# A change to a kernel

A Trainium2 kernel in raw Bass. Each change is traced through the code before it is run; then its result is given, and at the end why.

## The inputs

From the reference program:

~~~python
D_MODEL = 2048
BATCH = 1
SEQ = 256
DEPTH = 1
CHUNK = 64
D_MIX = D_MODEL
D_A = D_MIX // 2
D_B = D_MIX // 4
D_C = D_MIX - D_A - D_B
CONV_A = 3
GMLP_BLOCK = 128
HEADS_B = 4
HEAD_DIM_B = D_B // HEADS_B
CONV_C = 31
D_IN = 3 * D_A + 2 * D_B + 2 * D_C
N_EXPERTS = 32
N_GROUPS = 8
EXPERTS_PER_GROUP = N_EXPERTS // N_GROUPS
TOP_K = 2
D_EXPERT = D_MODEL // 4
MOE_BLOCK = 256
LN_EPS = 1e-5
DEEPNORM_ALPHA = (2 * DEPTH) ** 0.25
DEEPNORM_BETA = (8 * DEPTH) ** -0.25
kernel_name = "hybrid_conv_gmlp_conformer_grouped_moe_deepnorm"
_drawn_inputs = setup_inputs
def setup_inputs(seed: int = 0) -> dict:
    key = jax.random.key(seed)
    ks = jax.random.split(key, 24)
    L, D, E, F = DEPTH, D_MODEL, N_EXPERTS, D_EXPERT
    nrm = lambda k, shape, scale: jax.random.normal(k, shape, jnp.float32) * scale
    return {
        "x": nrm(ks[0], (BATCH, SEQ, D), 1.0),
        "ln_in_g": 1.0 + nrm(ks[1], (D,), 0.02),
        "ln_in_b": nrm(ks[2], (D,), 0.02),
        "w_in": nrm(ks[3], (L, D, D_IN), D ** -0.5),
        "conv_a": nrm(ks[4], (L, CONV_A, D_A), CONV_A ** -0.5),
        "gate_ws": nrm(ks[5], (L, HEADS_B, GMLP_BLOCK, GMLP_BLOCK), GMLP_BLOCK ** -0.5),
        "gate_bs": 1.0 + nrm(ks[6], (L, HEADS_B, GMLP_BLOCK), 0.1),
        "ln_v_g": 1.0 + nrm(ks[7], (L, D_B), 0.02),
        "ln_v_b": nrm(ks[8], (L, D_B), 0.02),
        "conv_c": nrm(ks[9], (L, CONV_C, D_C), CONV_C ** -0.5),
        "conv_c_b": nrm(ks[10], (L, D_C), 0.02),
        "ln_c_g": 1.0 + nrm(ks[11], (L, D_C), 0.02),
        "ln_c_b": nrm(ks[12], (L, D_C), 0.02),
        "w_out": nrm(ks[13], (L, D_MIX, D), DEEPNORM_BETA * D_MIX ** -0.5),
        "ln1_g": 1.0 + nrm(ks[14], (L, D), 0.02),
        "ln1_b": nrm(ks[15], (L, D), 0.02),
        "w_router": nrm(ks[16], (D, E), D ** -0.5),
        "b_router": nrm(ks[17], (E,), 0.01),
        "w1": nrm(ks[18], (L, E, D, F), D ** -0.5),
        "w3": nrm(ks[19], (L, E, D, F), D ** -0.5),
        "w2": nrm(ks[20], (L, E, F, D), DEEPNORM_BETA * F ** -0.5),
        "ln2_g": 1.0 + nrm(ks[21], (L, D), 0.02),
        "ln2_b": nrm(ks[22], (L, D), 0.02),
    }
def setup_inputs(seed=0):
    import zlib
    import numpy as np
    out = dict(_drawn_inputs(seed))
    spreads = {}
    factors = {'ln_v_g': 8.0,
     'ln_v_b': 14.447,
     'conv_c_b': 3.38,
     'ln_c_g': 13.762,
     'ln_c_b': 8.0,
     'ln2_g': 7.641,
     'ln2_b': 7.818}
    for name, (base, spread) in spreads.items():
        noise = np.random.default_rng([zlib.crc32(name.encode()), seed]).standard_normal(out[name].shape)
        drawn = base * np.exp(spread * noise) if base else spread * noise
        out[name] = __import__('jax').numpy.asarray(drawn.astype(out[name].dtype))
    for name, factor in factors.items():
        out[name] = (out[name] * factor).astype(out[name].dtype)
    return out
~~~

## The kernel

This version passes the check below. Parts that the changes do not touch are left out, as marked.

~~~python
from contextlib import ExitStack
import concourse.bass as bass
from concourse import mybir
P = 128
F32 = mybir.dt.float32
F32R = mybir.dt.float32r
I32 = mybir.dt.int32
ALU = mybir.AluOpType
ACT = mybir.ActivationFunctionType
AX_X = mybir.AxisListType.X
EPS = 1e-5
ALPHA = 2.0 ** 0.25
FAR = 1e30
def hybrid_layer(nc, x, ln_in_g, ln_in_b, w_in, conv_a, gate_ws, gate_bs, ln_v_g, ln_v_b,
                 conv_c, conv_c_b, ln_c_g, ln_c_b, w_out, ln1_g, ln1_b, w_router, b_router,
                 w1, w3, w2, ln2_g, ln2_b, out):
    _, SEQ, D = x.shape
    TT = SEQ // P
    KT = D // P
    TAPS_A, D_A = conv_a.shape[1:]
    TAPS_C, D_C = conv_c.shape[1:]
# ... lines 22 to 24 left out
    E = w_router.shape[1]
    FE = w1.shape[3]
    FT = FE // P
    CW = 512
    CT = CW // P
    NG, GE = 8, 4
    CAP = 64
    BLOCKS = SEQ // CAP
    PAIRS = E // 2
    NC = D // CW
    N_IN = w_in.shape[2] // CW
    N_OUT = NC
    N_MIX = N_IN + N_OUT
# ... lines 38 to 42 left out
    ROWS = ROW_A + 2 * TAPS_A
# ... lines 44 to 46 left out
    UNIT = 4
    UNITS = KT // UNIT
# ... lines 49 to 53 left out
    PRODUCTS = ((0, 0), (0, 1), (1, 0))
# ... lines 55 to 65 left out
    with ExitStack() as ctx:
        def sb(name, shape, dt=F32):
            return ctx.enter_context(nc.sbuf_tensor(name, shape, dt))
        def sem(name):
            return ctx.enter_context(nc.semaphore(name))
# ... lines 71 to 75 left out
        area_a = sb("area_a", [P, TT, D])
        area_b = sb("area_b", [P, TT, D])
# ... lines 78 to 80 left out
        area_d = sb("area_d", [P, KT, SEQ])
        area_g = sb("area_g", [P, 2, D])
        psum = ctx.enter_context(nc.psum_tensor("psum", [P, 8, CW], F32))
# ... lines 84 to 87 left out
        in_part = [nc.alloc_sbuf_tensor_at("in_high", [P, KT, SEQ], F32R, offset=c_at),
# ... lines 89 to 106 left out
        at = 0
# ... lines 108 to 114 left out
        ln_rows = ln_all[0:2 * KT, 0, :]
        rows = rows_all[0:ROWS, 0, :]
        ln_chan = sb("ln_chan", [P, 4, KT])
        gain = sb("gain", [P, 2, KT])
        scale1 = sb("scale1", [P, TT])
        ident = sb("ident", [P, P])
        ones = sb("ones", [P, P])
        mean_w = sb("mean_w", [P, P])
        before = sb("before", [P, P])
# ... lines 124 to 129 stand in the diff
        rstd = sb("rstd", [P, TT, 4])
        v_stats = sb("v_stats", [P, TT, 6])
        c_rstd = sb("c_rstd", [P, 2, SEQ])
        rank = sb("rank", [P, TT, (BLOCKS + 1) * E])
        gate = sb("gate", [P, TT, (BLOCKS + 1) * E])
        one_hot = sb("one_hot", [P, 2, TT, 2 * CAP])
        one_hot_t = sb("one_hot_t", [P, TT, P], F32R)
        slot_gate = sb("slot_gate", [P, 1])
        overflow = sb("overflow", [P, 1], I32)
        flat_d = area_d[:].rearrange("p k s -> p (k s)")
        y_sb = flat_d[:, 0:NC * CW].rearrange("p (b d) -> p b d", b=NC)
        y_high, y_low = (nc.alloc_sbuf_tensor_at(f"y_{name}", [P, 2, CW], F32R, offset=d_at + 4 * 2 * CW * i)
                         for i, name in enumerate(("high", "low")))
        silu_h, hidden, hidden_2, rt_2 = (flat_d[:, n * CW:(n + 1) * CW] for n in (4, 5, 6, 7))
        hidden_t = hidden_2.rearrange("p (f s) -> p f s", f=FT)
        rt = rt_2.rearrange("p (n w) -> p n w", w=TT * E)
        ln2_scale, ln2_shift = slot0[:, 0:D], slot0[:, D:2 * D]
        router_w = sb("router_w", [P, 2 * KT * E])
        w_rt, w_scaled = (router_w[:, n * KT * E:(n + 1) * KT * E].rearrange("p (k e) -> p k e", k=KT)
                          for n in range(2))
        w_sums, logit_rows = (one_hot[:, 1, t, 0:2 * E].rearrange("p (r e) -> p r e", r=2) for t in range(2))
# ... lines 151 to 156 stand in the diff
        s_small, s_ws, s_g, s_vrow, s_out = (
            sem(n) for n in ("rows_loaded", "ws_loaded", "ln_rows_loaded", "v_rows_loaded", "stored"))
        raw_loaded = [sem(f"raw_unit_loaded{i}") for i in range(UNITS)]
        s_ln, ln_turned, ln_chan_ready = sem("ln_rows_loaded_small"), sem("ln_rows_turned"), sem("ln_chan_ready")
        h_cm_ready = [sem(f"h_channel_major_ready{i}") for i in range(2)]
        first_low, in_low_pool = sem("first_low_half_ready"), sem("in_low_pool_ready")
        loaded = [sem(f"expert_half_loaded{i}") for i in range(SLOTS)]
        s_tail = sem("last_rows_loaded")
        high_ready, pool_low, dve_low = sem("high_ready"), sem("pool_low_ready"), sem("dve_low_ready")
        in_high, in_low = sem("in_high_ready"), sem("in_low_ready")
        consts = sem("consts_ready")
        units_done = sem("units_done")
        experts_done = sem("expert_units_done")
        drained = [sem(f"psum_drained{i}") for i in range(3)]
        extra_ready, extra_drained = sem("extra_ready"), sem("extra_drained")
        dve_step = sem("dve_step")
        var_ready, root_ready = sem("var_ready"), sem("root_ready")
        scale_ready, normed, stats_done = sem("norm_scale_ready"), sem("normed"), sem("stats_done")
        h0_ready, vn_ready, conv_c_step = sem("h0_ready"), sem("vn_ready"), sem("conv_c_step")
        z_ready, z_used, y_b_done = sem("z_ready"), sem("z_used"), sem("y_b_done")
        c_mean, c_sq, c_var, c_varused, c_norm, yc_done = (
            sem(n) for n in ("c_mean_ready", "c_squares_ready", "c_var_ready", "c_var_used", "c_normed", "y_c_done"))
# ... lines 179 to 184 stand in the diff
            sem(n) for n in ("logits_ready", "probs_ready", "picks_ready", "ranks_ready"))
        flag_ready = sem("flag_ready")
        onehot_ready = sem("onehot_ready")
        slot_gates_ready, slot_gates_kept = sem("slot_gates_ready"), sem("slot_gates_kept")
        y_high_ready, gates_done = sem("y_high_ready"), sem("token_gates_ready")
        gather_ready, gather_drained = sem("gather_ready"), sem("gather_drained")
        silu_ready, hidden_ready = sem("silu_ready"), sem("hidden_ready")
        ht_ready, ht_drained = sem("hidden_t_ready"), sem("hidden_t_drained")
        gt_ready, gt_drained = sem("onehot_t_ready"), sem("onehot_t_drained")
        y_ready, y_drained = sem("y_ready"), sem("y_drained")
        comb_ready, comb_added = sem("combined_ready"), sem("combined_added")
        y_out, y_out_scaled, y_out_pool = sem("y_out"), sem("y_out_scaled"), sem("y_out_pool")
        def chunk_psum(n):
            b = 2 * (n % 3)
            return psum[:, b:b + 2, :]
        def channel_psum(n):
# ... lines 201 to 206 stand in the diff
            for t in range(TT):
                sp.dma_start(area_a[:, t, :], x[0, t * P:(t + 1) * P, :]).then_inc(s_x[t], 16)
                if t == 0:
                    for r, src in enumerate((ln_in_g, ln_in_b)):
                        sp.dma_start(ln_rows[r * KT:(r + 1) * KT, :],
                                     src.rearrange("(k p) -> k p", p=P)).then_inc(s_ln, 16)
            for u in range(N_UNITS):
                n, q = divmod(u, UNITS)
                if n < N_IN:
                    src = w_in[0][:, in_cols[n]:in_cols[n] + CW]
                else:
                    src = w_out[0][:, (n - N_IN) * CW:(n - N_IN + 1) * CW]
# ... lines 219 to 264 left out
            for r in range(2):
                for m in range(N_HALVES - 2, N_HALVES):
                    at = slice(r * D, (r + 1) * D)
# ... lines 268 to 298 left out
        def _(pool):
# ... lines 300 to 314 left out
            def input_low(k):
                pool.wait_ge(in_high, TT * k + 1)
                tiles = slice(4 * k, 4 * k + 4)
                nc.gpsimd.tensor_tensor(in_part[1][:, tiles, 0:P], area_d[:, tiles, 0:P],
                                        in_part[0][:, tiles, 0:P].bitcast(F32), ALU.subtract).then_inc(in_low_pool, 1)
            input_low(0)
            for u in range(N_UNITS):
# ... lines 322 to 324 left out
                if u % UNITS < UNITS - 1:
                    pool.wait_ge(high_ready, u + 1)
                    high, low = w_part[u % SPLITS]
                    tiles = slice(0, UNIT // 2 if u == 0 else UNIT)
                    nc.gpsimd.tensor_tensor(low[:, tiles], raw_unit(u)[:, tiles], high[:, tiles].bitcast(F32),
# ... lines 330 to 336 stand in the diff
            pool.wait_ge(y_out_scaled, 1)
            nc.gpsimd.tensor_tensor(last, last, ln2_shift[:, D // 2:], ALU.add).then_inc(y_out_pool, 1)
        CONSTS = 9
        @block.tensor
        def _(pe):
            pe.wait_ge(consts, CONSTS)
            def turn_rows(ready, t):
                for g in range(KT // 4):
                    if g % 2 == 0:
                        pe.wait_ge(ready, 2 * t + g // 2 + 1)
                    for j in range(4):
                        k = 4 * g + j
                        mm = pe.transpose(psum[:, 4 * t + g, j * P:(j + 1) * P],
                                          area_b[:, t, k * P:(k + 1) * P], ident[:])
                    mm.then_inc(extra_ready, 1)
            pe.wait_ge(s_ln, 16 * 2)
            pe.transpose(psum[:, 7, 0:2 * KT], ln_rows, ident[0:2 * KT, 0:2 * KT]).then_inc(ln_turned, 1)
# ... lines 354 to 365 left out
            def channels(n):
# ... lines 367 to 369 left out
                for q in range(UNITS):
# ... lines 371 to 375 left out
                    for k in range(UNIT):
                        kk = UNIT * q + k
                        for c in range(CT):
                            for a, b in PRODUCTS:
                                mm = pe.matmul(o[:, c, :], w[a][:, k, c * P:(c + 1) * P], in_part[b][:, kk, :],
                                               start=kk == 0 and a + b == 0 and c % 2 == 0,
                                               stop=kk == KT - 1 and a == 1, skip_group_check=True)
                    mm.then_inc(units_done, 1)
            def tokens(n, after=()):
                after = dict(after)
                if n >= 3:
                    pe.wait_ge(drained[n % 3], n // 3)
                o = chunk_psum(n)
                for q in range(UNITS):
                    w = unit(UNITS * n + q)
# ... lines 391 to 402 stand in the diff
            channels(0)
            pe.wait_ge(s_small, 16 * 6)
            for c in range(CT):
                mm = pe.transpose(psum[:, 6, c * ROWS:(c + 1) * ROWS], rows[:, c * P:(c + 1) * P],
                                  ident[0:ROWS, 0:ROWS])
            pe.wait_ge(s_ln, 16 * 4)
            pe.transpose(psum[:, 6, CT * ROWS:CT * ROWS + 2 * KT], ln_rows,
                         ident[0:2 * KT, 0:2 * KT]).then_inc(extra_ready, 1)
            pe.wait_ge(s_ws, 16)
            for h in range(HEADS):
                mm = pe.transpose(psum[:, 7, h * P:(h + 1) * P], ws_raw[:, h, :], ident[:])
            mm.then_inc(extra_ready, 1)
# ... lines 415 to 420 left out
            for h in range(HEADS):
                for t in range(TT):
                    mm = pe.matmul(z[:, h, t * P:(t + 1) * P], v_tm[:, t, h * P:(h + 1) * P], ws_t[:, h, :],
# ... lines 424 to 429 left out
            for c in range(CT):
                mm = pe.matmul(psum[:, 6, 0:SEQ], mean_w[:], yc[:, c, :], start=c == 0, stop=c == CT - 1)
# ... lines 432 to 434 left out
            for c in range(CT):
                mm = pe.matmul(psum[:, 7, 0:SEQ], mean_w[:], sigm[:, c, :], start=c == 0, stop=c == CT - 1)
            mm.then_inc(c_var, 1)
# ... lines 438 to 442 left out
            def turn_sums(c):
                n = N_IN + c
                if c == 0:
                    pe.wait_ge(rows_kept, 1)
                    pe.wait_ge(c_varused, 1)
                else:
                    pe.wait_ge(r_kept, TT * c)
                for t in range(TT):
# ... lines 451 to 472 stand in the diff
                    pe.wait_ge(rows_scaled, 1)
                    pe.wait_ge(logits_fixed, 1)
                elif c >= 2:
                    pe.wait_ge(x1_ready, c - 1)
                for r in range(2):
                    one_row = ident[0:2 * NC, r * NC + c:r * NC + c + 1].to_broadcast([2 * NC, P])
                    mm = pe.matmul(psum[:, b + r, :], one_row, rows_1, start=True, stop=True)
# ... lines 480 to 491 stand in the diff
            pe.matmul(psum[:, 1, 2 * E:3 * E], ones[:], picks[:, 0:E], start=False, stop=False, skip_group_check=True)
            pe.matmul(psum[:, 1, E:3 * E], ones[:], picks, start=False, stop=True,
                      skip_group_check=True).then_inc(ranks_ready, 1)
            def gather(it, b, g):
                for j in range(4):
                    for t in range(TT):
                        mm = pe.matmul(psum[:, 2 + g % 2, j * P:(j + 1) * P],
                                       area_b[:, t, (4 * g + j) * P:(4 * g + j + 1) * P],
                                       one_hot[:, b, t, :], start=t == 0, stop=t == TT - 1)
                mm.then_inc(gather_ready, 1)
# ... lines 502 to 508 left out
            def combine(it, c):
# ... lines 510 to 515 left out
                for t in range(TT):
                    pe.matmul(psum[:, 4 + t, :], one_hot_t[:, t, :], y_high[:, c % 2, :], start=True, stop=False)
                    mm = pe.matmul(psum[:, 4 + t, :], one_hot_t[:, t, :], y_low[:, c % 2, :], start=False, stop=True)
                mm.then_inc(comb_ready, 1)
            def combine_last(c):
# ... lines 521 to 526 left out
                for t in range(TT):
                    mm = pe.matmul(psum[:, 2 * (c % 2) + t, :], one_hot_t[:, t, :].bitcast(F32), y_sb[:, c, :],
                                   start=True, stop=True)
                mm.then_inc(comb_ready, 1)
            def slot_gates(it, b):
                pe.wait_ge(gather_drained, 4 * it + 2)
                pe.wait_ge(gates_done, 1)
                for t in range(TT):
                    mm = pe.matmul(psum[:, 3, 0:2], one_hot[:, b, t, :], gate[:, t, bass.ds(2 * it, 2)],
                                   start=t == 0, stop=t == TT - 1)
                mm.then_inc(slot_gates_ready, 1)
            def step(i2, s, behind, ahead, first=False, last=False):
                it = TWO * i2 + s
                for j in range(2 * UNITS):
                    if j < UNITS:
                        pe.wait_ge(gather_drained, 4 * it + j + 1)
                    w = [half.rearrange("p (k f) -> p k f", f=CW) for half in arrived(i2, s, j)]
                    for k in range(UNIT):
                        kk = UNIT * (j % UNITS) + k
                        r = kk % (2 * UNIT)
                        for i in range(2):
                            mm = pe.matmul(psum[i * CAP:(i + 1) * CAP, j // UNITS, :],
# ... lines 549 to 582 stand in the diff
                    pe.wait_ge(comb_added, NC * it)
                if first:
                    pe.wait_ge(x1_ready, NC)
                for f in range(FT):
                    w = [half.rearrange("p (r c d) -> p r c d", r=2, c=NC) for half in arrived(i2, s, 2 * UNITS + f)]
                    if last and f == FT - 1:
                        pe.wait_ge(s_tail, 16 * 2)
                    for c in range(NC):
                        for i in range(2):
                            mm = pe.matmul(psum[i * CAP:(i + 1) * CAP, 4 + c, :],
                                           hidden_t[:, f, i * CAP:(i + 1) * CAP], w[i][:, f % 2, c, :],
                                           start=f == 0, stop=f == FT - 1)
                        if f == FT - 1:
                            mm.then_inc(y_ready, 1)
                    if f < FT - 1:
                        mm.then_inc(experts_done, 1)
# ... lines 599 to 626 left out
        def _(act):
            act.dma_start(rows[0:TAPS_C, :], conv_c[0]).then_inc(s_small, 16)
            for r, src in enumerate((conv_c_b, ln_c_g, ln_c_b)):
                act.dma_start(rows[TAPS_C + r:TAPS_C + r + 1, :], src).then_inc(s_small, 16)
            for h in range(2):
                act.dma_start(rows[ROW_A + h * TAPS_A:ROW_A + (h + 1) * TAPS_A, :],
                              conv_a[0][:, h * CW:(h + 1) * CW]).then_inc(s_small, 16)
# ... lines 634 to 636 left out
            def root(n, t):
                act.wait_ge(var_ready, n)
                act.activation(rstd[:, t, 1], rstd[:, t, 0], ACT.Sqrt).then_inc(root_ready, 1)
            def normalise_tile(t):
                act.wait_ge(scale_ready, t + 1)
                for h in range(2):
                    cols = slice(h * D // 2, (h + 1) * D // 2)
# ... lines 644 to 654 stand in the diff
            def high(u):
                act.wait_ge(raw_loaded[u % UNITS], 16 * (u // UNITS + 1))
                if u >= SPLITS:
                    act.wait_ge(units_done, u - SPLITS + 1)
                act.activation(w_part[u % SPLITS][0][:], raw_unit(u), ACT.Copy).then_inc(high_ready, 1)
            def input_plain(g):
                t, k = divmod(4 * g, KT)
                act.wait_ge(extra_ready, g + 1)
                for j in range(4):
                    ins = act.activation(area_d[:, k + j, t * P:(t + 1) * P], psum[:, g, j * P:(j + 1) * P],
                                         ACT.Identity, scale=ln_chan[:, 0, k + j:k + j + 1],
                                         bias=ln_chan[:, 1, k + j:k + j + 1])
                ins.then_inc(h_cm_ready[1], 1)
            def input_high(g):
# ... lines 669 to 671 left out
                at = slice(k, k + 4), slice(t * P, (t + 1) * P)
# ... lines 673 to 742 left out
            for u in range(1, N_UNITS):
# ... lines 744 to 750 left out
                if u == 9 * UNITS - 1:
                    act.wait_ge(c_varused, 1)
                    act.activation(c_rstd[:, 1, :], c_rstd[:, 0, :], ACT.Sqrt).then_inc(root_ready, 1)
                if u == UNITS * N_IN + 2:
                    act.wait_ge(rows_summed, 1)
                    act.activation(logit_rows, psum[:, 6, 0:2 * E].rearrange("p (r e) -> p r e", r=2),
                                   ACT.Copy).then_inc(rows_kept, 1)
                for c in range(2):
                    if u == UNITS * (N_IN + 2 + c):
                        keep_sums(c)
                n, q = divmod(u - 1, UNITS)
                if q == 0 and 1 <= n <= N_IN:
# ... lines 763 to 775 stand in the diff
                    act.wait_ge(gather_ready, 4 * it + g + 1)
                    for k in range(4 * g, 4 * g + 4):
                        ins = act.activation(gathered[:, k, :], psum[:, 2 + g % 2, k % 4 * P:(k % 4 + 1) * P],
                                             ACT.Identity, scale=gain[:, 0, k:k + 1], bias=gain[:, 1, k:k + 1])
                    ins.then_inc(gather_drained, 1)
            def keep_y_high(it, c):
                act.wait_ge(y_ready, NC * it + c + 1)
                if c >= 2:
                    act.wait_ge(comb_ready, NC * it + c - 1)
                act.activation(y_high[:, c % 2, :], psum[:, 4 + c, :], ACT.Copy).then_inc(y_high_ready, 1)
            def keep_y_last(c):
                act.wait_ge(y_ready, NC * (PAIRS - 1) + c + 1)
                act.activation(y_sb[:, c, :], psum[:, 4 + c, :], ACT.Copy).then_inc(y_drained, 1)
            def keep_slot_gates(it):
                act.wait_ge(slot_gates_ready, it + 1)
                act.activation(slot_gate[0:CAP], psum[0:CAP, 3, 0:1], ACT.Copy)
                act.activation(slot_gate[CAP:P], psum[CAP:P, 3, 1:2], ACT.Copy).then_inc(slot_gates_kept, 1)
            def step(it, behind, ahead):
                if behind:
                    keep_y_high(it - 1, 0)
                    keep_y_high(it - 1, 1)
                keep_slot_gates(it)
                keep_gathered(it, (2, 3))
                if behind:
                    keep_y_high(it - 1, 2)
                    keep_y_high(it - 1, 3)
# ... lines 802 to 814 stand in the diff
                step(it, it > 0, it < PAIRS - 1)
            for c in range(NC):
                keep_y_last(c)
            act.wait_ge(flag_ready, 1)
            more = act.value_load(overflow[0:1, 0:1], min_val=0, max_val=1)
            with act.If(more > 0):
                keep_gathered(PAIRS, (0, 1))
# ... lines 822 to 830 left out
            act.activation(area_b[:, TT - 1, D // 2:], area_a[:, TT - 1, D // 2:], ACT.Identity,
                           scale=rstd[:, TT - 1, 2:3], bias=rstd[:, TT - 1, 3:4]).then_inc(normed, 1)
        @block.vector
        def _(dve):
            v = nc.vector
            steps = [0]
            def link(ins):
                steps[0] += 1
                ins.then_inc(dve_step, 1)
                dve.wait_ge(dve_step, steps[0])
# ... lines 841 to 849 left out
            def scale_shift(ready):
                dve.wait_ge(s_g, 32)
                for t in range(TT):
                    for h in range(2):
                        cols = slice(h * D // 2, (h + 1) * D // 2)
                        dst = area_b[:, t, cols]
# ... lines 856 to 963 left out
            def conv_a_half(a):
# ... lines 965 to 970 left out
                first = CT * TAPS_A * a
                for k in range(TAPS_A):
                    for c in range(CT):
# ... lines 974 to 976 left out
                        src = gated_x[:, c, k:k + SEQ]
                        if k == 0:
                            ins = v.tensor_scalar(work[:, c, :], src, tap, None, ALU.mult)
                        else:
                            ins = v.scalar_tensor_tensor(out=work[:, c, :], in0=src, scalar=tap, in1=work[:, c, :],
                                                         op0=ALU.mult, op1=ALU.add)
                        ins.then_inc(conv_step, 1)
                dve.wait_ge(conv_step, first + CT * TAPS_A)
            def gate_a(a):
                n = N_FIRST + 3 * a + 2
                dve.wait_ge(units_done, UNITS * (n + 1))
                v.tensor_tensor(area_d[:, CT * a:CT * (a + 1), :], work, channel_psum(n),
                                ALU.mult).then_inc(drained[0], 1)
            def low_output(q):
                dve.wait_ge(in_high, TT * KT // 4 + q + 1)
                tiles = slice(4 * q, 4 * q + 4)
# ... lines 993 to 1008 stand in the diff
            glu_product()
            conv_c_taps(0, 10)
            low(3)
            v_statistics()
            conv_c_taps(10, 12)
# ... lines 1014 to 1030 left out
            dve.wait_ge(units_done, UNITS * N_IN)
            low_output(0)
            gate_a(1)
            for q in range(1, UNITS):
                low_output(q)
            low(10)
            for n in range(N_IN, N_MIX):
# ... lines 1038 to 1045 stand in the diff
            def t2(ap):
                return ap.rearrange("p (t e) -> p t e", t=TT)
            def g4(ap):
                return ap.rearrange("p (g e) -> p g e", e=GE)
            probs, sel, picks, wins, small = (rt[:, n, :] for n in (0, 1, 5, 6, 7))
            dve.wait_ge(rows_kept, 1)
            for t in range(TT):
                link(v.scalar_tensor_tensor(out=logit_bias[:, t * E:(t + 1) * E], in0=logit_rows[:, 0, :],
                                            scalar=rstd[:, t, 3:4], in1=logit_rows[:, 1, :],
# ... lines 1055 to 1061 stand in the diff
                    link(ins)
            ins.then_inc(logits_fixed, 1)
            link(v.tensor_scalar(scale1[:], rstd[:, :, 2], 1.0, None, ALU.mult))
            dve.wait_ge(probs_ready, 1)
            link(v.tensor_tensor(t2(sel), t2(probs), b_rt[:].unsqueeze(1).to_broadcast([P, TT, E]), ALU.add))
            s4 = g4(sel)
            beats = rt_2[:, 2 * TT * E:5 * TT * E].rearrange("p (g e j) -> p g e j", e=GE, j=GE - 1)
            NGT = TT * NG
            for e in range(GE):
# ... lines 1071 to 1073 left out
                if e > 0:
                    ins = v.tensor_tensor(beats[:, :, e, 0:e], s4[:, :, e:e + 1].to_broadcast([P, NGT, e]),
# ... lines 1076 to 1079 left out
            scores, first, scratch = (rt_2[:, 2 * TT * E + n * NGT:2 * TT * E + (n + 1) * NGT] for n in range(3))
            link(v.tensor_reduce(scores, g4(small), AX_X, ALU.add))
            best = rstd[:, :, 0]
            s3, d3, c3 = (ap.rearrange("p (t g) -> p t g", t=TT) for ap in (scores, first, scratch))
            by_tile = best.unsqueeze(2).to_broadcast([P, TT, NG])
# ... lines 1085 to 1089 left out
            v.scalar_tensor_tensor(out=g4(picks), in0=g4(wins), scalar=GE - 2.5,
                                   in1=first.unsqueeze(2).to_broadcast([P, NGT, GE]),
                                   op0=ALU.is_ge, op1=ALU.mult).then_inc(picks_ready, 1)
            def place(it, b):
                now = rank[:, :, bass.ds(2 * it, 2)].unsqueeze(3).to_broadcast([P, TT, 2, CAP])
                v.tensor_tensor(one_hot[:, b].rearrange("p t (i s) -> p t i s", i=2),
                                slot_no[:].rearrange("p (t i) s -> p t i s", t=TT), now,
                                ALU.is_equal).then_inc(onehot_ready, 1)
            dve.wait_ge(ranks_ready, 1)
            dve.wait_ge(picks_ready, 1)
# ... lines 1100 to 1106 stand in the diff
                ins = v.tensor_tensor(gate[:, :, b * E:(b + 1) * E], t2(small),
                                      best.unsqueeze(2).to_broadcast([P, TT, E]), ALU.mult)
# ... lines 1109 to 1117 stand in the diff
                place(it + 1, 1 - s)
            def hide(it):
                dve.wait_ge(silu_ready, it + 1)
                dve.wait_ge(slot_gates_kept, it + 1)
                dve.wait_ge(experts_done, (STEP_UNITS - 1) * it + 2 * UNITS)
                for h in range(2):
                    cols = slice(h * CW // 2, (h + 1) * CW // 2)
                    ins = v.scalar_tensor_tensor(out=hidden[:, cols].rearrange("p (r n) -> p n r", r=2),
# ... lines 1126 to 1129 left out
                ins.then_inc(hidden_ready, 1)
            def keep_y_low(before_it, c):
                dve.wait_ge(y_high_ready, NC * before_it + c + 1)
                v.tensor_tensor(y_low[:, c % 2, :], psum[:, 4 + c, :], y_high[:, c % 2, :].bitcast(F32),
                                ALU.subtract).then_inc(y_drained, 1)
            def add_combined(it, c, at, done):
                dve.wait_ge(comb_ready, NC * it + c + 1)
                cols = slice(c * CW, (c + 1) * CW)
                v.tensor_tensor(area_a[:, 0, cols], area_a[:, 0, cols], psum[:, at, :], ALU.add)
                v.tensor_tensor(area_a[:, 1, cols], area_a[:, 1, cols], psum[:, at + 1, :],
                                ALU.add).then_inc(comb_added, 1)
                if done:
                    dve.wait_ge(comb_added, NC * it + c + 1)
                    v.bn_stats(stats[:, 0, c, :], area_a[:, 0, cols])
                    v.bn_stats(stats[:, 1, c, :], area_a[:, 1, cols]).then_inc(stats_done, 1)
            def lows_and_adds(it, before_it, done):
                keep_y_low(before_it, 0)
                keep_y_low(before_it, 1)
                add_combined(it, 0, 4, done)
                keep_y_low(before_it, 2)
                add_combined(it, 1, 4, done)
                keep_y_low(before_it, 3)
                add_combined(it, 2, 4, done)
# ... lines 1153 to 1159 stand in the diff
                    ins = v.scalar_tensor_tensor(out=area_a[:, t, cols], in0=area_a[:, t, cols], scalar=mv[:, t, 0:1],
                                                 in1=psum[:, b, :], op0=ALU.subtract, op1=ALU.mult)
                link(ins)
                for t in range(TT):
                    ins = v.scalar_tensor_tensor(out=area_a[:, t, cols], in0=area_a[:, t, cols],
                                                 scalar=scale1[:, t:t + 1], in1=psum[:, b + 1, :],
                                                 op0=ALU.mult, op1=ALU.add)
                ins.then_inc(x1_ready, 1)
            for it in range(PAIRS):
                if it < PAIRS - 1:
                    place_ahead(it, it % 2, it > 0)
                if it == 0:
                    for c in range(NC):
                        scaled_x1(c)
                    dve.wait_ge(x1_ready, NC)
# ... lines 1175 to 1225 left out
~~~

## The check

Each version is built for the chip and then run in the instruction-level simulator with its race detector on. The run must end, and the outputs must be finite and agree with the reference within bounds. A version can fail by a data race, a semaphore race, a deadlock, NaN or inf, wrong values, a read of memory that it has not written, or a refusal by the build. The simulator fills memory that was never written with NaN and refuses most reads of bytes that still belong to an earlier tile. The race detector takes semaphore waits and drains, with what follows from them, as order. Queue order serves between TensorE's matmuls and transposes, except in the row-tile case below; on another engine it does not order a compute instruction's write after an earlier compute instruction's read, whatever the distance. It also counts as data races, when nothing orders them, two engines on one PSUM bank and 32-partition quadrant, reads included; two matmuls from different row tiles of one tiling mode into one bank and quadrant; and two Pool instructions in which different Q7 cores both read or both write the same 16 partitions, the cores being counted from each operand's start partition. A wait on an engine's compute instruction covers its earlier compute instructions. Most reads of SBUF or PSUM bytes last written under another tensor's name are refused, padding included.

## Change 1, to the kernel above

~~~diff
--- before.py
+++ after.py
@@ -124,6 +124,7 @@
         slot_no = sb("slot_no", [P, 2 * TT, CAP])
         group_key = sb("group_key", [P, TT, NG])
         table_scratch = sb("table_scratch", [P, 2])
+        fold = sb("fold", [P, E])
         b_rt = sb("b_rt", [P, E])
         stats = sb("stats", [P, TT, NC, 6])
         mv = sb("mv", [P, TT, 2])
@@ -151,6 +152,7 @@
         logit_bias = one_hot[:, 0].rearrange("p t s -> p (t s)")[:, 0:TT * E]
         slots = [slot0[:], flat_g] + [ring[:, i, :] for i in range(SLOTS - 2)]
         rows_1 = router_w[0:2 * NC, 0:CW]
+        logit_part = c_rstd[:, 0, :]
         gathered = area_c[:].rearrange("p k s -> p (k s)")[:, 0:KT * P].rearrange("p (k s) -> p k s", k=KT)
         s_rt, s_g2, s_gain = sem("router_weights_loaded"), sem("ln2_rows_loaded"), sem("gain_loaded")
         s_x = [sem(f"x_loaded{t}") for t in range(TT)]
@@ -179,6 +181,8 @@
         conv_step = sem("conv_a_step")
         x1_ready, rows_scaled = sem("scaled_x1_ready"), sem("ln1_rows_scaled")
         rows_spread, first_sums, s_rows = sem("ln1_rows_spread"), sem("first_tile_sums"), sem("ln1_rows_loaded")
+        tile0_done, part_ready, part_kept = sem("first_tile_products_done"), sem("logit_part_ready"), sem("logit_part_kept")
+        normed_late = sem("second_half_normed")
         w_sums_ready, rows_summed, rows_kept = sem("w_sums_ready"), sem("rows_summed"), sem("rows_kept")
         r_turned, r_kept, logits_fixed = sem("sums_turned"), sem("sums_kept"), sem("logits_fixed")
         logits_ready, probs_ready, picks_ready, ranks_ready = (
@@ -201,6 +205,11 @@
             return chunk_psum(n).rearrange("p b (c s) -> p (b c) s", s=SEQ)
         def spread(row):
             return row.partition_broadcast(P)
+        def group_of(g, t):
+            half, r = divmod(g, 2)
+            rows_of = area_a[:, t, half * D // 2:(half + 1) * D // 2].rearrange("p (s k) -> p k s", s=P)
+            return (area_b[:, t, g * CW:(g + 1) * CW].rearrange("p (k s) -> p k s", k=UNIT),
+                    rows_of[:, r * UNIT:(r + 1) * UNIT])
         block = ctx.enter_context(nc.Block())
         @block.sync
         def _(sp):
@@ -330,7 +339,7 @@
                                             ALU.subtract).then_inc(pool_low, 1)
             pool.wait_ge(s_rows, 16 * 2)
             nc.gpsimd.tensor_scalar(rows_1, rows_1, ALPHA, None, ALU.mult).then_inc(rows_scaled, 1)
-            pool.wait_ge(normed, 2 * TT + UNITS * TT + 1)
+            pool.wait_ge(normed, 2 * TT + UNITS // 2 * TT + 1)
             pool.wait_ge(s_g2, 16 * 2)
             last = area_b[:, TT - 1, D // 2:]
             nc.gpsimd.tensor_tensor(last, last, ln2_scale[:, D // 2:], ALU.mult).then_inc(y_out_scaled, 1)
@@ -391,12 +400,17 @@
                     if n == N_IN:
                         pe.wait_ge(in_high, TT * KT // 4 + q + 1)
                         pe.wait_ge(in_low, GROUPS + q + 1)
-                    for k in range(UNIT):
+                    by_tile = n >= N_IN and q == UNITS - 1
+                    order = [(k, t) for k in range(UNIT) for t in range(TT)]
+                    if by_tile:
+                        order.sort(key=lambda at: at[1])
+                    for k, t in order:
                         kk = UNIT * q + k
-                        for t in range(TT):
-                            for a, b in PRODUCTS:
-                                mm = pe.matmul(o[:, t, :], in_part[a][:, kk, t * P:(t + 1) * P], w[b][:, k, :],
-                                               start=kk == 0 and a + b == 0, stop=kk == KT - 1 and a == 1)
+                        for a, b in PRODUCTS:
+                            mm = pe.matmul(o[:, t, :], in_part[a][:, kk, t * P:(t + 1) * P], w[b][:, k, :],
+                                           start=kk == 0 and a + b == 0, stop=kk == KT - 1 and a == 1)
+                        if by_tile and (k, t) == (UNIT - 1, 0):
+                            mm.then_inc(tile0_done, 1)
                     mm.then_inc(units_done, 1)
                     for job, c in after.get(q, ()):
                         job(c)
@@ -451,22 +465,34 @@
                     if t == 0:
                         pe.wait_ge(first_sums, c + 1)
                     else:
+                        if c == NC - 1:
+                            fold_part()
                         pe.wait_ge(drained[n % 3], n // 3 + 1)
                     for j in range(CT):
                         at = c * CW + j * P
                         mm = pe.transpose(psum[:, 6 + t, j * P:(j + 1) * P], area_a[:, t, at:at + P], ident[:])
                     mm.then_inc(r_turned, 1)
-            def logits(c):
+            def logits_part(c):
                 if c == 0:
                     pe.wait_ge(drained[2], 4)
-                for t in range(TT):
-                    pe.wait_ge(r_kept, TT * c + t + 1)
-                    for j in range(CT):
-                        k = CT * c + j
-                        mm = pe.matmul(psum[:, 4, t * E:(t + 1) * E], area_d[:, k, t * P:(t + 1) * P],
-                                       w_scaled[:, k, :], start=k == 0 and t == 0, stop=k == KT - 1,
-                                       skip_group_check=True)
-                return mm
+                pe.wait_ge(r_kept, TT * (c + 1))
+                for j in range(CT):
+                    mm = pe.matmul(psum[j * E:(j + 1) * E, 4, 0:SEQ], w_scaled[:, CT * c + j, :],
+                                   area_d[:, CT * c + j, :], start=c == 0, stop=c == NC - 2, skip_group_check=True)
+                if c == NC - 2:
+                    mm.then_inc(part_ready, 1)
+            def fold_part():
+                pe.wait_ge(part_kept, 1)
+                for t in range(TT):
+                    pe.matmul(psum[:, 5, t * E:(t + 1) * E], logit_part[:, t * P:(t + 1) * P], fold[:],
+                              start=t == 0, stop=False, skip_group_check=True)
+            def logits_rest():
+                for t in range(TT):
+                    pe.wait_ge(r_kept, TT * (NC - 1) + t + 1)
+                    for k in range(KT - CT, KT):
+                        mm = pe.matmul(psum[:, 5, t * E:(t + 1) * E], area_d[:, k, t * P:(t + 1) * P],
+                                       w_scaled[:, k, :], start=False, stop=k == KT - 1, skip_group_check=True)
+                mm.then_inc(logits_ready, 1)
             def spread_rows(c):
                 b = 4 + 2 * (c % 2)
                 if c == 0:
@@ -480,12 +506,10 @@
                 mm.then_inc(rows_spread, 1)
             tokens(N_IN)
             tokens(N_IN + 1, {1: [(turn_sums, 0)]})
-            tokens(N_IN + 2, {1: [(turn_sums, 1)], 2: [(logits, 0)]})
-            tokens(N_IN + 3, {0: [(logits, 1)], 1: [(turn_sums, 2)], 2: [(logits, 2)]})
+            tokens(N_IN + 2, {1: [(turn_sums, 1)], 2: [(logits_part, 0)]})
+            tokens(N_IN + 3, {0: [(logits_part, 1)], 1: [(turn_sums, 2)], 2: [(logits_part, 2)]})
             turn_sums(3)
-            logits(3).then_inc(logits_ready, 1)
-            spread_rows(0)
-            spread_rows(1)
+            logits_rest()
             pe.wait_ge(picks_ready, 1)
             picks = rt[:, 5, :]
             pe.matmul(psum[:, 1, 0:2 * E], before[:], picks, start=True, stop=False, skip_group_check=True)
@@ -549,34 +573,29 @@
                                            gathered[:, kk, i * CAP:(i + 1) * CAP], w[i][:, r, :],
                                            start=kk == 0, stop=kk == KT - 1)
                     mm.then_inc(experts_done, 1)
-                    if j < 2:
-                        if j == 0:
-                            if behind:
-                                pe.wait_ge(gt_drained, it)
-                            slot_gates(it, s)
-                        else:
-                            pe.wait_ge(slot_gates_kept, it + 1)
+                    if j == 1:
+                        if behind:
+                            pe.wait_ge(gt_drained, it)
+                        slot_gates(it, s)
                         if first:
-                            pe.wait_ge(normed, 2 * TT + TT * (3 + j))
-                        gather(it, s, 2 + j)
+                            pe.wait_ge(normed_late, 2 * TT)
+                        gather(it, s, 2)
+                        pe.wait_ge(slot_gates_kept, it + 1)
+                        gather(it, s, 3)
                     if behind and 2 <= j < 2 + NC:
                         combine(it - 1, j - 2)
-                    if first and j in (3, 5):
-                        spread_rows((j + 1) // 2)
+                    if first and 3 <= j < 3 + NC:
+                        spread_rows(j - 3)
                 if ahead:
                     pe.wait_ge(onehot_ready, it + 2)
                     gather(it + 1, 1 - s, 0)
                     gather(it + 1, 1 - s, 1)
                 pe.wait_ge(hidden_ready, it + 1)
-                if ahead:
-                    pe.wait_ge(gather_drained, 4 * it + 5)
                 for f in range(FT):
-                    mm = pe.transpose(psum[:, 2, f * P:(f + 1) * P], hidden[:, f * P:(f + 1) * P], ident[:])
+                    mm = pe.transpose(psum[:, 0, f * P:(f + 1) * P], hidden[:, f * P:(f + 1) * P], ident[:])
                 mm.then_inc(ht_ready, 1)
-                if ahead:
-                    pe.wait_ge(gather_drained, 4 * it + 6)
-                for t in range(TT):
-                    mm = pe.transpose(psum[:, 3, t * P:(t + 1) * P], one_hot[:, s, t, :], ident[:])
+                for t in range(TT):
+                    mm = pe.transpose(psum[:, 1, t * P:(t + 1) * P], one_hot[:, s, t, :], ident[:])
                 mm.then_inc(gt_ready, 1)
                 pe.wait_ge(ht_drained, it + 1)
                 if behind:
@@ -644,11 +663,9 @@
                     act.activation(area_b[:, t, cols], area_a[:, t, cols], ACT.Identity,
                                    scale=rstd[:, t, 2:3], bias=rstd[:, t, 3:4]).then_inc(normed, 1)
             def normalise_group(g):
-                half, r = divmod(g, 2)
-                for t in range(TT):
-                    rows_of = area_a[:, t, half * D // 2:(half + 1) * D // 2].rearrange("p (s k) -> p k s", s=P)
-                    act.activation(area_b[:, t, g * CW:(g + 1) * CW].rearrange("p (k s) -> p k s", k=UNIT),
-                                   rows_of[:, r * UNIT:(r + 1) * UNIT], ACT.Identity,
+                for t in range(TT):
+                    dst, src = group_of(g, t)
+                    act.activation(dst, src, ACT.Identity,
                                    scale=rstd[:, t, 2:3], bias=rstd[:, t, 3:4]).then_inc(normed, 1)
             def bring_table(n, function):
                 act.activation(table_scratch[:, n:n + 1], ones[:, 0:1], function)
@@ -763,13 +780,15 @@
                     after_chunk(n - 1)
             keep_sums(2)
             bring_table(0, ACT.Sqrt)
+            act.wait_ge(part_ready, 1)
+            act.activation(logit_part, psum[:, 4, 0:SEQ], ACT.Copy).then_inc(part_kept, 1)
             keep_sums(3)
             root(4, slice(0, TT))
             bring_table(1, ACT.Sigmoid)
             act.wait_ge(logits_fixed, 1)
             act.activation(rt[:, 0, :], rt[:, 7, :], ACT.Sigmoid).then_inc(probs_ready, 1)
             act.wait_ge(scale_ready, TT * 2)
-            for g in range(UNITS):
+            for g in range(UNITS // 2):
                 normalise_group(g)
             def keep_gathered(it, groups):
                 for g in groups:
@@ -802,13 +821,15 @@
                 act.wait_ge(experts_done, (STEP_UNITS - 1) * it + UNITS)
                 act.activation(silu_h, psum[:, 0, :], ACT.Silu).then_inc(silu_ready, 1)
                 if ahead:
-                    keep_gathered(it + 1, (0, 1))
+                    keep_gathered(it + 1, (0,))
                 act.wait_ge(ht_ready, it + 1)
-                act.activation(hidden_t, psum[:, 2, :].rearrange("p (f s) -> p f s", f=FT),
+                act.activation(hidden_t, psum[:, 0, :].rearrange("p (f s) -> p f s", f=FT),
                                ACT.Copy).then_inc(ht_drained, 1)
                 act.wait_ge(gt_ready, it + 1)
-                act.activation(one_hot_t[:], psum[:, 3, 0:TT * P].rearrange("p (t s) -> p t s", t=TT),
+                act.activation(one_hot_t[:], psum[:, 1, 0:TT * P].rearrange("p (t s) -> p t s", t=TT),
                                ACT.Copy).then_inc(gt_drained, 1)
+                if ahead:
+                    keep_gathered(it + 1, (1,))
             act.wait_ge(s_gain, 16 * 2)
             keep_gathered(0, (0, 1))
             for it in range(PAIRS):
@@ -993,16 +1014,23 @@
                 v.tensor_tensor(in_part[1][:, tiles, :], area_d[:, tiles, :], in_part[0][:, tiles, :].bitcast(F32),
                                 ALU.subtract).then_inc(in_low, 1)
             def residual(n):
-                dve.wait_ge(units_done, UNITS * (n + 1))
                 cols = slice((n - N_IN) * CW, (n - N_IN + 1) * CW)
                 for t in range(TT):
+                    if t == 0:
+                        dve.wait_ge(tile0_done, n - N_IN + 1)
+                    else:
+                        dve.wait_ge(units_done, UNITS * (n + 1))
                     v.scalar_tensor_tensor(out=area_a[:, t, cols], in0=area_b[:, t, cols], scalar=ALPHA,
                                            in1=chunk_psum(n)[:, t, :], op0=ALU.mult, op1=ALU.add).then_inc(
                                                first_sums if t == 0 else drained[n % 3], 1)
-                dve.wait_ge(first_sums, n - N_IN + 1)
-                dve.wait_ge(drained[n % 3], n // 3 + 1)
-                for t in range(TT):
+                    if t == 0:
+                        dve.wait_ge(first_sums, n - N_IN + 1)
+                    else:
+                        dve.wait_ge(drained[n % 3], n // 3 + 1)
                     link(v.bn_stats(stats[:, t, n - N_IN, :], area_a[:, t, cols]))
+                    if n == N_MIX - 1:
+                        link(v.bn_aggr(mv[:, t, :], stats[:, t]))
+            link(v.tensor_reduce(fold[:], ident[:].rearrange("p (j e) -> p e j", e=E), AX_X, ALU.add))
             low(0)
             low(1)
             low(2)
@@ -1038,8 +1066,6 @@
                 residual(n)
                 if n < N_MIX - 1:
                     low(n + 1)
-            for t in range(TT):
-                link(v.bn_aggr(mv[:, t, :], stats[:, t]))
             variance(slice(0, TT))
             norm_scale(5, slice(0, TT))
             dve.wait_ge(scale_ready, TT * 2)
@@ -1055,7 +1081,7 @@
                                             op0=ALU.mult, op1=ALU.add))
             dve.wait_ge(logits_ready, 1)
             for t in range(TT):
-                ins = v.scalar_tensor_tensor(out=small[:, t * E:(t + 1) * E], in0=psum[:, 4, t * E:(t + 1) * E],
+                ins = v.scalar_tensor_tensor(out=small[:, t * E:(t + 1) * E], in0=psum[:, 5, t * E:(t + 1) * E],
                                              scalar=rstd[:, t, 2:3], in1=logit_bias[:, t * E:(t + 1) * E],
                                              op0=ALU.mult, op1=ALU.add)
                 if t < TT - 1:
@@ -1100,7 +1126,16 @@
             link(v.scalar_tensor_tensor(out=rank[:, :, 0:E], in0=t2(psum[:, 1, 0:TT * E]), scalar=1.0, in1=t2(picks),
                                         op0=ALU.add, op1=ALU.mult))
             place(0, 0)
+            for g in range(UNITS // 2, UNITS):
+                for t in range(TT):
+                    dst, src = group_of(g, t)
+                    v.tensor_scalar(dst, src, rstd[:, t, 2:3], rstd[:, t, 3:4], ALU.mult, ALU.add).then_inc(
+                        normed_late, 1)
+            dve.wait_ge(normed_late, 2 * TT)
+            link(v.tensor_reduce(best[:, 0:1], psum[:, 1, 2 * E:3 * E], AX_X, ALU.max))
             link(v.tensor_tensor(small, probs, picks, ALU.mult))
+            v.tensor_scalar(overflow[:], best[:, 0:1], float(CAP), None, ALU.is_gt).then_inc(flag_ready, 1)
+            dve.wait_ge(flag_ready, 1)
             link(v.tensor_reduce(best, t2(small), AX_X, ALU.add))
             link(v.reciprocal(best, best))
             for b in range(BLOCKS + 1):
@@ -1109,9 +1144,6 @@
             ins.then_inc(gates_done, 1)
             for b in range(1, BLOCKS + 1):
                 link(v.tensor_scalar(rank[:, :, b * E:(b + 1) * E], rank[:, :, 0:E], -1.0 * CAP * b, None, ALU.add))
-            dve.wait_ge(gates_done, 1)
-            link(v.tensor_reduce(best[:, 0:1], psum[:, 1, 2 * E:3 * E], AX_X, ALU.max))
-            v.tensor_scalar(overflow[:], best[:, 0:1], float(CAP), None, ALU.is_gt).then_inc(flag_ready, 1)
             def place_ahead(it, s, behind):
                 if behind:
                     dve.wait_ge(gt_ready, it)
@@ -1153,7 +1185,8 @@
                 add_combined(it, 3, 4, done)
             def scaled_x1(c):
                 dve.wait_ge(rows_spread, c + 1)
-                dve.wait_ge(normed, 2 * TT + TT * (c // 2 + 1) * 2)
+                if c < NC // 2:
+                    dve.wait_ge(normed, 2 * TT + UNITS // 2 * TT)
                 cols = slice(c * CW, (c + 1) * CW)
                 b = 4 + 2 * (c % 2)
                 for t in range(TT):
~~~

### Trace

1. Hunks, in order (TT=2, KT=16, NC=4, E=32, CT=4, UNITS=4, N_IN=10).
- New SBUF `fold` [128,32]; `logit_part` is a view of `c_rstd[:, 0, :]` [128,256].
- New semaphores `tile0_done`, `part_ready`, `part_kept`, `normed_late`; helper `group_of`.
- Pool waits `normed` 9 instead of 13.
- PE `tokens`: the last unit of chunks 10..13 is sorted by tile and raises `tile0_done`.
- PE: `fold_part` inside `turn_sums(3)` (bank 5); `logits_part` (bank 4, four quadrants); `logits_rest` (bank 5).
- PE: `spread_rows(0)`, `(1)` leave the pre-loop; all four run at j=3..6 of the first step.
- PE `step`: `slot_gates` and both gathers at j=1; transposes move from banks 2/3 to 0/1; two `gather_drained` waits go.
- ACT: copy of bank 4 to `logit_part`; only groups 0,1 normalised; copies from banks 0/1; `keep_gathered(it+1,(1,))` moves last.
- DVE: `residual` per tile, `bn_aggr` inside it, `fold` reduce, logits read from bank 5, groups 2,3 normalised on DVE, overflow moved earlier, `scaled_x1` wait changed.

2. `normed`. The old total before the tail was 4+8=12, with Pool waiting for 13. Now ACT gives 4+2·2=8 and the tail activation makes 9. The constant matches. `scaled_x1(0)` and `(1)` wait for 8. For c=2,3, DVE's own reads of `area_a` are closed by `dve.wait_ge(normed_late, 2 * TT)`.

3. `tile0_done`. In chunk 10, q=3, the order is (0,0)..(3,0),(0,1)..(3,1). The increment sits on the last product of (3,0), and `units_done` on (3,1), a different matmul. Four chunks give 4; `residual` waits 1..4. `chunk_psum(n)[:, t, :]` is bank 2(n%3)+t, so DVE reads tile 0's bank while PE writes the next bank. No shared bank. Reuse waits on `drained`, raised by t=1, a later DVE instruction that covers t=0. `bn_aggr` follows a linked `bn_stats`.

4. `logits_part`. Output `psum[j*32:(j+1)*32, 4, 0:256]` starts at partitions 0,32,64,96, all legal column tiles, K=128. The Trainium skill, "PSUM — Partial Sum Buffer", states that the start flag clears bits per bank and written quadrant, so the four groups (start at c=0, stop at c=2) are independent. Bank 4 last held chunk 11 (11%3=2); `drained[2]`≥4 is `residual(11)`. `r_kept`≥2(c+1) covers both token tiles. The ACT copy waits `part_ready`, raised on the last matmul of c=2.

5. Is `c_rstd[:,0,:]` free? Its printed reader is ACT's Sqrt at u=35. `turn_sums(0)` waits `rows_kept`, a later ACT instruction, and `part_ready` follows on PE. That orders the overwrite, which stays under the name `c_rstd`.

6. `fold` and bank 5. `fold[p,e]` sums `ident[p, j*32+e]` over j, so it is 1 where p%32=e, and `fold_part` adds the four quadrant partials into [token, e]. The linked reduce precedes every `residual`, and `fold_part` follows the `first_sums`≥4 wait. Whether DVE has waited for `consts` before reading `ident` lies in lines left out. Bank 5: t=0 starts and clears bits, t=1 overwrites columns 32:64, and `logits_rest` adds k=12..15. No other matmul enters bank 5 between. ACT order `keep_sums(2)`, copy, `keep_sums(3)` makes no cycle, since `part_ready` needs only `r_kept`≥6.

7. Counts in `step`. `gather_ready` still rises in the order 0,1,2,3 per step. At j=1, `slot_gates` waits `gather_drained`≥4it+2, which frees banks 2 and 3. `gather(it,s,3)` waits `slot_gates_kept`. At it=0, `normed_late`≥4 covers `area_b` groups 2,3. ACT's `keep_gathered(it+1,(1,))` precedes PE's j=1 wait of the next step and needs nothing later from PE. `spread_rows(0)` at j=3 keeps its `logits_fixed` wait, covering DVE's read of bank 5. `hide(0)` follows `scaled_x1(0..3)`, and PE reaches j=6 without `hidden_ready`. No deadlock shows.

8. The transposes into banks 0 and 1. They follow `hidden_ready`≥it+1. `hide` waits `silu_ready`, so ACT's read of bank 0 is covered, and `hide` itself is covered by its increment. The write side is ordered.

9. Who next writes bank 0 after `act.activation(hidden_t, psum[:, 0, :]...)`? The j=0 matmuls of step it+1. PE has already run `pe.wait_ge(ht_drained, it + 1)`. Closed.

10. Who next writes bank 1 after `act.activation(one_hot_t[:], psum[:, 1, 0:TT * P]...)`? `j // UNITS` is 1 from j=4 of step it+1. At j=1 of that step `behind` holds and `pe.wait_ge(gt_drained, it)` asks for it+1 in the old numbering, exactly that copy. Run it=0: the copy makes `gt_drained` 1; step 1 waits ≥1 at j=1, before j=4. At it=15 the wait is 15, the copy of step 14. Also `gather_drained`≥4it+2 comes from the ACT instruction after that copy. After step 15, `combine_last` writes banks 0..3; its waits are left out.

11. ACT reads banks 2/3 in `keep_gathered(it+1,·)` while PE writes 0, 1 and then 4..7. The removed `gather_drained` waits guarded banks 2/3, which the transposes no longer use. The ahead gathers reuse banks 2/3 after j=2,3 waited 4it+3 and 4it+4. `keep_gathered(it+1,(1,))` overwrites `gathered[4:8]`, ordered by `gather_ready`, later on PE than the matmuls reading it.

12. Bank 1 before the loop. DVE's max-reduce of `psum[:, 1, 64:96]` now comes before `gates_done`. PE's first write at j=4 of step 0 follows `slot_gates`, which waits `gates_done`≥1. The rank matmuls into bank 1 wait `picks_ready`, long after `residual(12)`.

13. The moved reduce writes `best[:, 0:1]`, that is `rstd[:, 0, 0]`. The DVE normalise reads `rstd[:, t, 2:4]` and is waited by `normed_late`. Earlier DVE readers of `best` precede `picks`, and `dve.wait_ge(picks_ready, 1)` covers them. ACT's `root(4)` read is covered through `probs_ready`. ACT's groups 0,1 read only indices 2,3. The `overflow` read of `best` is closed before the sum-reduce by `dve.wait_ge(flag_ready, 1)`. `small` is overwritten after ACT's Sigmoid, covered by `probs_ready`.

14. DVE writes `area_b` groups 2,3: the latest earlier readers are DVE's `residual`, each waited by `first_sums` or `drained`. Both pointer scalars are fp32 at partition 0. The permuted layout is the one ACT used. `gather(0,0,0/1)` depends on left-out waits for `normed`; if they are 6 and 8 they remain reachable, and the printed lines do not show them.

15. Bank 5 again: `fold_part` writes after chunk 11's drain (step 4, same PE queue). Banks 6/7 in `spread_rows(1)` at j=4 follow `r_kept`≥8 from `logits_rest`. At it=0 the down matmuls wait `x1_ready`≥4.

16. Weighing. No printed line shows a race, a stuck count or a wrong sum. The riskiest new access is ACT's read of bank 1 against the next step's j=4 matmuls, closed by `pe.wait_ge(gt_drained, it)` at j=1. The remaining risk lies in unseen parts: the overflow branch, `combine_last` and the `consts` wait before `fold`. The forecast is a pass.

Verdict before the run: it passes the check (chance of passing: 66 in 100).

### Result

The version passed the check. It also gave the right result on a Trainium2 chip.

## Why change 1 passed

A near version failed with a data race:

~~~text
PsumBankConflict: PSUM bank conflict (core 0): PE WRITE(psum) and the earlier DVE READ(psum) both use PSUM bank 1, partitions 0-31, and nothing orders them: the earlier instruction is DVE instruction #308 and engine PE is only synchronized with DVE instructions through #303.
Prior Instruction I-8396 : DVE TensorReduce wait:S[token_gates_ready]>=1 out=[dt.float32@rstd_set:[[8, 128], [4, 1]]] in=[dt.float32@psum_set+576:[[4096, 128], [1, 32]]] op=AluOpType.max axis=AxisListType.X  update:S[dve_step]++1
[cut]
~~~

From that version to this one:

~~~diff
--- before.py
+++ after.py
@@ -1133,5 +1133,8 @@
                         normed_late, 1)
             dve.wait_ge(normed_late, 2 * TT)
+            link(v.tensor_reduce(best[:, 0:1], psum[:, 1, 2 * E:3 * E], AX_X, ALU.max))
             link(v.tensor_tensor(small, probs, picks, ALU.mult))
+            v.tensor_scalar(overflow[:], best[:, 0:1], float(CAP), None, ALU.is_gt).then_inc(flag_ready, 1)
+            dve.wait_ge(flag_ready, 1)
             link(v.tensor_reduce(best, t2(small), AX_X, ALU.add))
             link(v.reciprocal(best, best))
@@ -1142,7 +1145,4 @@
             for b in range(1, BLOCKS + 1):
                 link(v.tensor_scalar(rank[:, :, b * E:(b + 1) * E], rank[:, :, 0:E], -1.0 * CAP * b, None, ALU.add))
-            dve.wait_ge(gates_done, 1)
-            link(v.tensor_reduce(best[:, 0:1], psum[:, 1, 2 * E:3 * E], AX_X, ALU.max))
-            v.tensor_scalar(overflow[:], best[:, 0:1], float(CAP), None, ALU.is_gt).then_inc(flag_ready, 1)
             def place_ahead(it, s, behind):
                 if behind:
~~~

The weak place was PSUM bank 1 at the start of step 0. DVE's max-reduce reads `psum[:, 1, 2 * E:3 * E]`; the message's offset 576 is 512 + 64. PE likely writes it next at j=4, where `j // UNITS` becomes 1; the message does not name that write.

The message reports that nothing orders the two accesses. The rule stands in the Trainium skill, "PSUM — Partial Sum Buffer": two engines on one bank and quadrant need a semaphore order, whatever the columns.

In the near version the reduce stood after the `gates_done` increment. PE's `pe.wait_ge(gates_done, 1)` in `slot_gates` likely reached #303. Four `rank` updates follow (BLOCKS = 4), which makes the reduce #308, outside that wait.

The kernel before the change had the reduce in the same late place. There j=3 ran `spread_rows(2)`, whose `pe.wait_ge(x1_ready, c - 1)` waits on `scaled_x1(0)`, a later DVE instruction. With `spread_rows(j - 3)` that wait falls at j=5, after the bank 1 write.

The passing version moves the reduce ahead of the `gate` products. The `gates_done` wait at j=1 then covers it before j=4. The added `dve.wait_ge(flag_ready, 1)` orders the `overflow` read of `best` before the sum-reduce rewrites it; no run without that wait is shown.

The trace in hindsight. Step 12 decided it: the reduce precedes `gates_done`, and `slot_gates` waits for that before j=4. Step 12 did not note that the `x1_ready` wait, moved from j=3 to j=5, was the guard lost. Step 16 ranked ACT's bank 1 copy as riskiest, while the near version broke on DVE's read. Steps 6, 7, 8, 10, 13 and 14, among others, rested partly on left-out lines: what orders `fold`'s read of `ident`, the call of `hide`, its operands, the waits of `combine_last`, the earlier readers of `best`, the first gathers' waits. The pass settles these for the paths the run took; whether it entered the overflow branch is not shown.

To carry over. When a PE job is moved to a later point in a loop, list the waits it carries and check which earlier PSUM reads by other engines they covered. Each such read must be covered by an increment (on the read itself, on a later compute instruction or an explicit drain of its engine, on work that has waited for one of these, or on anything its engine issues after that drain) that PE still waits on before its next write to that bank and quadrant.
